# A change to a kernel

A Trainium2 kernel in Tile for eight cores. Each change is traced through the code before it is run; then its result is given, and at the end why.

## The inputs

From the reference program:

~~~python
D_MODEL = 1024
BATCH = 1
SEQ = 512
DEPTH = 1
CTX_LEN = 256
GRID_W = 64
D_SSD = 1024
SSD_HEAD_DIM = 64
SSD_HEADS = D_SSD // SSD_HEAD_DIM
SSD_GROUPS = 4
SSD_HPG = SSD_HEADS // SSD_GROUPS
SSD_STATE = 128
SSD_CONV = 5
SSD_CHUNK = 128
D_CONV = 1024
SC_WIDTH = 3
D_MIX = D_SSD + D_CONV
XBC_DIM = D_SSD + 2 * SSD_GROUPS * SSD_STATE
IN_COLS = D_SSD + XBC_DIM + 2 * SSD_HEADS + 3 * D_CONV
PEER_HEADS = 8
PEER_N_KEYS = 128
PEER_N_EXPERTS = PEER_N_KEYS * PEER_N_KEYS
PEER_TOPK = 16
PEER_QUERY_DIM = 256
PEER_HALF = PEER_QUERY_DIM // 2
PEER_BLOCK = 128
N_MOD = 6
EPS = 1e-6
kernel_name = "hymba_ssd_shortconv_peer_prefix_block"
_drawn_inputs = setup_float32
def setup_float32(seed: int = 0) -> dict:
    key = jax.random.key(0)
    ks = jax.random.split(key, 24)
    nrm = lambda k, shape, s: jax.random.normal(k, shape, jnp.float32) * s
    gain = lambda k, n: 1.0 + nrm(k, (DEPTH, n), 0.05)
    u = jax.random.uniform(ks[10], (DEPTH, 2, SSD_HEADS), jnp.float32)
    dt0 = jnp.exp(u * (np.log(0.1) - np.log(0.001)) + np.log(0.001)).astype(jnp.float32)
    dt_bias = dt0 + jnp.log(-jnp.expm1(-dt0))
    a_log = jnp.log(jax.random.uniform(ks[11], (DEPTH, 2, SSD_HEADS), jnp.float32, 1.0, 16.0))
    return {
        'x': nrm(ks[0], (BATCH, SEQ, D_MODEL), 1.0),
        'c': nrm(ks[1], (BATCH, D_MODEL), 1.0),
        'ctx': nrm(ks[2], (BATCH, CTX_LEN, D_MODEL), 1.0),
        'c_ctx': nrm(ks[3], (D_MODEL,), 1.0),
        'w_ada': nrm(ks[4], (DEPTH, D_MODEL, N_MOD * D_MODEL), 0.5 * D_MODEL ** -0.5),
        'b_ada': nrm(ks[5], (DEPTH, N_MOD * D_MODEL), 0.02),
        'g_pre_mix': gain(ks[6], D_MODEL),
        'g_post_mix': gain(ks[7], D_MODEL),
        'g_pre_ffn': gain(ks[8], D_MODEL),
        'g_post_ffn': gain(ks[9], D_MODEL),
        'w_in': nrm(ks[12], (DEPTH, D_MODEL, IN_COLS), D_MODEL ** -0.5),
        'ssd_conv_w': nrm(ks[13], (DEPTH, SSD_CONV, XBC_DIM), SSD_CONV ** -0.5),
        'ssd_conv_b': nrm(ks[14], (DEPTH, XBC_DIM), 0.02),
        'ssd_dt_bias': dt_bias,
        'ssd_a_log': a_log,
        'ssd_d': 1.0 + nrm(ks[15], (DEPTH, SSD_HEADS), 0.1),
        'ssd_norm_g': gain(ks[16], D_SSD),
        'sc_conv_w': nrm(ks[17], (DEPTH, SC_WIDTH, D_CONV), SC_WIDTH ** -0.5),
        'sc_norm_g': gain(ks[18], D_CONV),
        'w_out': nrm(ks[19], (DEPTH, D_MIX, D_MODEL), D_MIX ** -0.5),
        'peer_w_q': nrm(ks[20], (DEPTH, D_MODEL, PEER_HEADS * PEER_QUERY_DIM), D_MODEL ** -0.5),
        'peer_keys': nrm(ks[21], (DEPTH, PEER_HEADS, 2, PEER_N_KEYS, PEER_HALF), PEER_HALF ** -0.5),
        'peer_u': nrm(ks[22], (DEPTH, PEER_N_EXPERTS, D_MODEL), D_MODEL ** -0.5),
        'peer_v': nrm(ks[23], (DEPTH, PEER_N_EXPERTS, D_MODEL), D_MODEL ** -0.5),
    }
def setup_float32(seed=0):
    import zlib
    import numpy as np
    out = dict(_drawn_inputs(seed))
    spreads = {}
    factors = {'g_post_ffn': 3.797}
    for name, (base, spread) in spreads.items():
        noise = np.random.default_rng([zlib.crc32(name.encode()), seed]).standard_normal(out[name].shape)
        drawn = base * np.exp(spread * noise) if base else spread * noise
        out[name] = __import__('jax').numpy.asarray(drawn.astype(out[name].dtype))
    for name, factor in factors.items():
        out[name] = (out[name] * factor).astype(out[name].dtype)
    return out
def setup_inputs():
    return {k: jnp.asarray(v).astype(jnp.bfloat16) for k, v in setup_float32(0).items()}
~~~

## The kernel

This version passes the check below. Parts that the changes do not touch are left out, as marked.

~~~python
import concourse.bass as bass
from concourse import mybir
DBG = None
F32 = mybir.dt.float32
F16 = mybir.dt.float16
BF = mybir.dt.bfloat16
U16 = mybir.dt.uint16
AF = mybir.ActivationFunctionType
OP = mybir.AluOpType
AX = mybir.AxisListType
GROUPS = [list(range(8))]
EPS = 1e-6
NEG = -3.0e38
LNEXP = "natural_log_exp_and_others"
def input_shard_spec():
    e = ("core_a", "core_b", "hbm")
    return {
        "peer_w_q": (None, None, e),
        "peer_keys": (None, e, None, None, None),
        "peer_u": (None, e, None),
        "peer_v": (None, e, None),
    }
def kernel(tc, ins, outs):
    nc = tc.nc
    V, S, P, T, Y = nc.vector, nc.scalar, nc.gpsimd, nc.tensor, nc.sync
    ds = bass.ds
    pid = nc.partition_id()
    def dump(name, ap, shape=None):
        if DBG is None:
            return
        t = nc.dram_tensor("dbg_" + name, list(ap.shape), ap.dtype)
        DBG["dbg_" + name] = 1
        Y.dma_start(out=t[:], in_=ap)
    def tt(out, a, b, op, e=V):
        return e.tensor_tensor(out=out, in0=a, in1=b, op=op)
    def ts(out, a, s1, op0, s2=None, op1=None, e=V, **k):
        if op1 is None:
            return e.tensor_scalar(out=out, in0=a, scalar1=s1, scalar2=None, op0=op0, **k)
        return e.tensor_scalar(out=out, in0=a, scalar1=s1, scalar2=s2, op0=op0, op1=op1, **k)
    def stt(out, a, s, b, op0, op1, **k):
        return V.scalar_tensor_tensor(out=out, in0=a, scalar=s, in1=b, op0=op0, op1=op1, **k)
    def act(out, a, f, **k):
        return S.activation(out=out, in_=a, func=f, **k)
    def bc(ap, shape):
        return ap.broadcast_to(shape)
    def sync(a, b, why):
        tc.add_manual_dep(getattr(a, "ins", a), getattr(b, "ins", b).name,
                          mybir.DependencyInfo(mybir.DependencyClass.Sync, mybir.DependencyReason.DATA), reason=why)
    def settab(name):
        S.preload_act_table_set(name)
    actt = act
# ... lines 52 to 55 left out
    ET = mybir.EngineType
    with ExitStack() as st:
# ... lines 58 to 60 left out
        def K(shape, dt, name):
            return keep.tile(shape, dt, name=name)
        def PS(shape, dt, tag, bufs):
            return ps.tile(shape, dt, tag=tag, bufs=bufs, name=tag)
        mid = tc.sbuf_pool(name="mid", bufs=1)
        midp = mid.__enter__()
        def M(shape, dt, name, **k):
            return midp.tile(shape, dt, name=name, **k)
        bulk = []
        def ld(e, out, in_, depth=2, after=None):
            i = e.dma_start(out=out, in_=in_)
            if len(bulk) >= depth:
                sync(i, bulk[-depth], "load pacing")
            if after is not None:
                sync(i, after, "an exchange goes first")
            bulk.append(i)
        cc16 = M([16, 128], BF, "cc16")
        Y.dma_start(out=cc16[0:8, :], in_=ins["c"][0].rearrange("(k p) -> k p", p=128))
        S.dma_start(out=cc16[8:16, :], in_=ins["c_ctx"].rearrange("(k p) -> k p", p=128))
        settab(LNEXP)
        xb = M([128, 6, 1024], BF, "xb")
        Y.dma_start(out=xb[:, 2:4, :], in_=x[0, 256:512].rearrange("(t p) d -> p t d", p=128))
        Y.dma_start(out=xb[:, 0:2, :], in_=x[0, 0:256].rearrange("(t p) d -> p t d", p=128))
        wadaA = M([128, 8, 256], BF, "wadaA")
        Y.dma_start(out=wadaA[:], in_=w_ada[:, :, ds(pid * 256, 256)])
        bulk.append(Y.dma_start(out=xb[:, 4:6, :], in_=ctx[0].rearrange("(t p) d -> p t d", p=128)))
        idf = K([128, 128], F32, "idf")
        P.memset(idf[:], 0.0)
        P.affine_select(out=idf[:], in_=idf[:], pattern=[[-1, 128]], base=0, channel_multiplier=1,
                        compare_op=OP.not_equal, fill=1.0)
        vr = M([128, 128], BF, "vr")
        V.memset(vr[:], 0.0)
        eps = K([128, 1], F32, "eps")
# ... lines 94 to 99 left out
        V.tensor_copy(out=idb[:], in_=idf[:])
        idh = K([128, 128], F16, "idh")
        V.tensor_copy(out=idh[:], in_=idf[:])
# ... lines 103 to 105 left out
        P.dma_start(out=vr[0:5, :], in_=cw[:, ds(pid * 128, 128)])
        P.dma_start(out=vr[5:10, :], in_=cw[:, ds(hp * 128 + 1024, 128)])
        P.dma_start(out=vr[10:15, :], in_=cw[:, ds(hp * 128 + 1536, 128)])
        P.dma_start(out=vr[15:16, :], in_=cb_[:, ds(pid * 128, 128)])
        P.dma_start(out=vr[16:17, :], in_=cb_[:, ds(hp * 128 + 1024, 128)])
        P.dma_start(out=vr[17:18, :], in_=cb_[:, ds(hp * 128 + 1536, 128)])
        P.dma_start(out=vr[18:21, :], in_=ins["sc_conv_w"][0][:, ds(pid * 128, 128)])
        Y.dma_start(out=vr[24:32, :], in_=ins["g_pre_mix"].rearrange("o (k p) -> (o k) p", p=128))
        Y.dma_start(out=vr[40:88, :], in_=ins["b_ada"].rearrange("o (k p) -> (o k) p", p=128))
        win = M([128, 8, 7, 128], BF, "win")
        wdt = M([128, 8, 32], BF, "wdt")
        def ldseg(i, off, after=None):
            ld(Y, win[:, :, i, :], w_in[:, :, ds(off, 128)], 2, after)
        ldseg(1, pid * 128 + 1024)
        dtb = M([128, 2, 2], BF, "dtb")
        Y.dma_start(out=dtb[:], in_=ins["ssd_dt_bias"][0][:, ds(pid * 2, 2)].unsqueeze(0).broadcast_to([128, 2, 2]))
        alog = M([128, 2, 2], BF, "alog")
        Y.dma_start(out=alog[:], in_=ins["ssd_a_log"][0][:, ds(pid * 2, 2)].unsqueeze(0).broadcast_to([128, 2, 2]))
        dsk = M([128, 2], BF, "dsk")
        Y.dma_start(out=dsk[:], in_=ins["ssd_d"][:, ds(pid * 2, 2)].broadcast_to([128, 2]))
        pcT = PS([128, 16], BF, "B", 2)
        T.transpose(out=pcT[:], in_=cc16[:], identity=idb[0:16, 0:16])
        cx = M([128, 16], F32, "cx")
        V.tensor_copy(out=cx[:], in_=pcT[:])
# ... lines 130 to 132 left out
        V.reciprocal(out=ec[:], in_=ec[:])
# ... lines 134 to 137 left out
        V.tensor_copy(out=csil[:, 0:2, :], in_=pc2)
        tt(cres[:], pc2, csil[:, 0:2, :], OP.subtract)
        V.tensor_copy(out=csil[:, 2:4, :], in_=cres[:])
# ... lines 141 to 145 left out
        def squares(t):
            j1 = M([128, 1024], BF, "junkA", tag="T2", bufs=1)
            act(j1[:], xb[:, t, :], AF.Square, accum_out=ssx[:, t:t + 1])
            j2 = M([128, 1024], BF, "junkV", tag="T1", bufs=1)
            stt(j2[:], xb[:, t + 1, :], 1.0, xb[:, t + 1, :], OP.mult, OP.mult, accum_out=ssx[:, t + 1:t + 2])
        def scales(t):
            sl = slice(t, t + 2)
            actt(rx[:, sl], ssx[:, sl], AF.Ln, scale=1.0 / 1024, bias=eps[:])
            actt(rx[:, sl], rx[:, sl], AF.Exp, scale=-0.5)
            for a in (t, t + 1):
                ts(dr[:, a, 0, :], idh[:], rx[:, a:a + 1], OP.mult)
            V.tensor_copy(out=r16[:, sl], in_=rx[:, sl])
            tt(rl[:, sl], rx[:, sl], r16[:, sl], OP.subtract)
            for a in (t, t + 1):
                ts(dr[:, a, 1, :], idh[:], rl[:, a:a + 1], OP.mult)
        hT = M([128, 8, 768], F16, "hT")
        ptk = {}
        def trans(k, t0, dst, toff, first, last, zs=(0, 1)):
            for z in zs:
                for t in (t0, t0 + 1):
                    T.matmul(out=dst[:, t - toff, :], lhsT=xb[:, t, 128 * k:128 * k + 128], rhs=dr[:, t, z, :],
                             start=(first and z == 0 and t == t0), stop=(last and z == 1 and t == t0 + 1),
                             skip_group_check=True)
        def ada_mm(w, nb, tag="B", bufs=2):
            pm = PS([128, nb, 4], F32, tag, bufs)
            for j in range(nb):
                for k in range(8):
                    T.matmul(out=pm[:, j, :], lhsT=w[:, k, 128 * j:128 * j + 128], rhs=csil[:, :, k],
                             start=(k == 0), stop=(k == 7))
            return pm
        def ada_ag(pm, nb, name, stream):
            tmp = M([128, nb, 2], F32, name + "t")
            V.tensor_copy(out=tmp[:], in_=pm[:, :, 2:4])
            snd = M([128, nb, 2], F32, name)
            ev = tt(snd[:], pm[:, :, 0:2], tmp[:], OP.add)
            rcv = M([128, 8, nb * 2], F32, name + "r")
            with tc.collective(replica_groups=GROUPS, shared_outs=[rcv[:]], sems=1, stream=stream) as c:
                inc = c.remote_dma_broadcast_einops(rcv[:], snd[:].rearrange("p a b -> p (a b)"), remote_sem=c.sems[0],
                                                    repeat="R p f -> S p R f")
                c.wait_inc(c.sems[0], inc, acquire=[rcv[:]])
            return rcv[:].rearrange("p r (j c) -> p (r j) c", c=2), ev
        for k, tg in enumerate(("A", "A", "A", "C", "U", "S")):
# ... lines 188 to 202 left out
        ldseg(6, pid * 128 + 5152)
        ldseg(4, pid * 128 + 3104)
        ldseg(0, pid * 128)
        wadaB = M([128, 8, 512], BF, "wadaB")
        for h in range(2):
            ld(Y, wadaB[:, :, 256 * h:256 * h + 256], w_ada[:, :, ds(pid * 512 + 2048 + 256 * h, 256)], 2)
        vr2 = M([40, 128], BF, "vr2")
        for i, nm in enumerate(("g_pre_ffn", "ssd_norm_g", "sc_norm_g", "g_post_mix", "g_post_ffn")):
            Y.dma_start(out=vr2[8 * i:8 * i + 8, :], in_=ins[nm].rearrange("o (k p) -> (o k) p", p=128))
        kn = M([128, 2, 128], BF, "kn")
        ld(Y, kn[:], ins["peer_keys"][0].rearrange("h o n d -> n (h o) d"), 2)
        xo = M([64, 1024], BF, "xo")
        Y.dma_start(out=xo[:], in_=x[0, ds(pid * 64, 64), :])
        wq = K([128, 8, 256], BF, "wq")
        ld(Y, wq[:], ins["peer_w_q"][0].rearrange("(k p) n -> p k n", p=128), 2)
        wo = M([128, 16, 1024], BF, "wo")
        wov = ins["w_out"][0].rearrange("(s p) n -> p s n", p=128)
        uT = K([128, 16, 8, 128], BF, "uT")
        uraw = uT[:].rearrange("p i k e -> p i (k e)")
        uv = ins["peer_u"][0].rearrange("(i p) d -> p i d", p=128)
        for i in (4, 5, 6, 7, 0, 1, 2, 3):
            ld(Y, wo[:, 2 * i:2 * i + 2, :], wov[:, 2 * i:2 * i + 2, :], 2)
        def ldu(i, after=None):
            ld(Y, uraw[:, 2 * i:2 * i + 2, :], uv[:, 2 * i:2 * i + 2, :], 2, after)
        for i in range(6):
# ... lines 228 to 235 left out
        T.transpose(out=pvr[:], in_=vr[:], identity=idb[:])
        vec = K([128, 128], F32, "vec")
        V.tensor_copy(out=vec[:, 0:88], in_=pvr[:, 0:88])
# ... lines 239 to 248 left out
        tt(shA[:], modA[:, 0:8, :], bc(bc2[:, 0:8], [128, 8, 2]), OP.add)
        def hevac(k, sl, src, c):
            if k % 2 == 0:
                act(hT[:, k, sl], src, AF.Identity, scale=gsA[:, k, c:c + 1], bias=shA[:, k, c:c + 1])
            else:
                ts(hT[:, k, sl], src, gsA[:, k, c:c + 1], OP.mult, shA[:, k, c:c + 1], OP.add)
        for k in range(8):
            hevac(k, slice(0, 512), ptk[k][:].rearrange("p a b -> p (a b)"), 0)
        def tri(name, op, sgn, dt):
            t = M([128, 128], dt, name)
            P.affine_select(out=t[:], in_=ones[:], pattern=[[-sgn, 128]], base=0, channel_multiplier=sgn,
                            compare_op=op, fill=0.0)
            return t
# ... lines 262 to 266 left out
        def mkdiag(js):
            for j in js:
                c_ = j if j < 15 else j + 3
                ts(diag[:, j, :], idb[:], vec[:, c_:c_ + 1], OP.mult)
# ... lines 271 to 284 left out
        def ctx_trans(k):
            pt = PS([128, 2, 2, 128], F32, "B", 2)
            for a in range(2):
                trans(k + a, 4, pt[:, a], 4, a == 0, a == 1)
            for a in range(2):
                hevac(k + a, slice(512, 768), pt[:, a].rearrange("p a b -> p (a b)"), 1)
        def proj(seg, lat):
            pp = PS([128, 512 if lat else 256], F32, "A", 3)
            for k in range(8):
                T.matmul(out=pp[:], lhsT=win[:, k, seg, :], rhs=hT[:, k, 0:512] if lat else hT[:, k, 512:768],
                         start=(k == 0), stop=(k == 7))
            return pp
        raws, rawcs = {}, {}
        def rawlat(seg):
            raws[seg] = raw = M([128, 8, 68], F16, f"raw{seg}")
            P.memset(raw[:, :, 0:2], 0.0)
            P.memset(raw[:, :, 66:68], 0.0)
            pp = proj(seg, True)
            act(raw[:, :, 2:66], pp[:].rearrange("p (r t) -> p r t", r=8), AF.Identity)
        def rawctx(seg):
            rawcs[seg] = rawc = M([128, 260], F16, f"rawc{seg}")
            P.memset(rawc[:, 0:2], 0.0)
            P.memset(rawc[:, 258:260], 0.0)
            ppc = proj(seg, False)
            V.tensor_copy(out=rawc[:, 2:258], in_=ppc[:])
# ... lines 310 to 336 left out
        V.tensor_copy(out=ah[:], in_=a4f)
# ... lines 338 to 343 left out
        def decay1(d, h):
            pEs[d, h] = pE = PS([128, 4, 128], F32, "CU"[h], 1)
            for c in range(4):
                j = 4 * c + 2 * d + h
                T.matmul(out=pE[:, c, :], lhsT=bc(ah[:, j:j + 1], [128, 128]), rhs=tr16[d][0][:],
                         start=(c == 0), stop=False, skip_group_check=True)
                T.matmul(out=pE[:, c, :], lhsT=bc(al[:, j:j + 1], [128, 128]), rhs=tr16[d][1][:],
                         start=False, stop=(c == 3), skip_group_check=True)
            Eds[d, h] = Ee = M([128, 512], F16, f"Ee{d}{h}")
            actt(Ee[:], pE[:].rearrange("p c l -> p (c l)"), AF.Exp)
        def decay2(d, h):
            pE = pEs[d, h]
            T.matmul(out=pE[:], lhsT=idb[:], rhs=bc(mk[d][:].unsqueeze(1), [128, 4, 128]), start=False, stop=True,
                     skip_group_check=True)
            L = M([128, 4, 128], F16, f"L{d}{h}")
            for c in range(4):
                j = 4 * c + 2 * d + h
                actt(L[:, c, :], pE[:, c, :], AF.Exp, bias=ncs[:, d, j:j + 1])
            Lds[d, h] = L
# ... lines 363 to 391 left out
        V.tensor_copy(out=gc[:], in_=pgc[:])
# ... lines 393 to 395 left out
        T.transpose(out=pvr2[:], in_=vr2[:], identity=idb[0:40, 0:40])
        V.tensor_copy(out=vec[:, 88:128], in_=pvr2[:])
# ... lines 398 to 401 left out
        V.tensor_copy(out=kT[:], in_=pk[:])
# ... lines 403 to 406 left out
        V.tensor_copy(out=xoT[:], in_=pxo[:])
# ... lines 408 to 410 left out
        gb = M([128, 512], F32, "gb", tag="T4", bufs=1)
        scT = M([128, 512], F16, "scT")
        yallA = M([128, 8, 64], F16, "yallA")
        yallB = M([128, 8, 64], F16, "yallB")
        def a2a(dst, src, stream):
            with tc.collective(replica_groups=GROUPS, shared_outs=[dst], sems=1, stream=stream) as c:
                inc = c.remote_dma_broadcast_einops(dst, src, remote_sem=c.sems[0], rearrange="R p S f -> S p R f")
                c.wait_inc(c.sems[0], inc, acquire=[dst])
        settab("silu_and_others")
        cT = {}
# ... lines 421 to 433 left out
        zs = M([128, 512], F32, "zs")
# ... lines 435 to 458 left out
        S.copy(out=cb16[:], in_=pcb[:])
        py = PS([128, 512], F32, "S", 1)
        T.matmul(out=py[:], lhsT=diag[:, 18, :], rhs=xsT[:, 0:512], start=True, stop=False, skip_group_check=True)
# ... lines 462 to 470 left out
        def gate_x(d, h):
            Mx = M([128, 512], F16, f"Mx{d}{h}")
            tt(Mx[:], cb16[:], Lds[d, h][:].rearrange("p c l -> p (c l)"), OP.mult)
            Mxs[d, h] = Mx
        def ydiag(d, h):
            for c in range(4):
                sl = slice(128 * c, 128 * c + 128)
                T.matmul(out=py[64 * h:64 * h + 64, sl], lhsT=xdt[:, c, d, h, :], rhs=Mxs[d, h][:, sl], start=False,
                         stop=False, skip_group_check=True)
        def yinter(d, h, c, last=False):
            sl = slice(128 * c, 128 * c + 128)
            T.matmul(out=py[64 * h:64 * h + 64, sl], lhsT=hen[:, d, c, 64 * h:64 * h + 64], rhs=Css[d, h][:, sl],
                     start=False, stop=last, skip_group_check=True)
        def states(i):
            pSs[i] = pS = PS([128, 2, 128], F32, "BABAA"[i], 2 if "BABAA"[i] == "B" else 3)
            for d, sq in ((0, fseq), (1, bseq)):
                t = sq[i]
                T.matmul(out=pS[:, d, :], lhsT=btok[:, t, :], rhs=xw[:, t, d].rearrange("p h f -> p (h f)"),
                         start=True, stop=True)
        def step(i):
            pS = pSs[i]
            for d, sq in ((0, fseq), (1, bseq)):
                if i == 0:
                    V.tensor_copy(out=hst[:, d], in_=pS[:, d])
                    continue
                for h in range(2):
                    hs = slice(64 * h, 64 * h + 64)
                    stt(hst[:, d, hs], hst[:, d, hs], edv[:, 2, sq[i], d, h:h + 1], pS[:, d, hs], OP.mult, OP.add)
                act(hen[:, d, sq[i + 1], :], hst[:, d, :], AF.Identity)
# ... lines 500 to 508 left out
        psc = PS([128, 512], F32, "U", 1)
# ... lines 510 to 522 left out
            for h in range(2):
                yinter(d, h, c)
        ydiag(1, 0)
        for d, c in ((0, 2), (1, 1)):
            for h in range(2):
                yinter(d, h, c)
        tt(scT[:], psc[:], gb[:], OP.mult)
        a2a(yallB[:], scT[:].rearrange("p (s f) -> p s f", s=8), "s0")
        ydiag(1, 1)
        for d, c in ((0, 3), (1, 0)):
            for h in range(2):
                yinter(d, h, c, d == 1 and h == 1)
        yg = M([128, 512], F16, "yg")
        evY = tt(yg[:], py[:], zs[:], OP.mult)
        a2a(yallA[:], yg[:].rearrange("p (s f) -> p s f", s=8), "s2")
        settab(LNEXP)
        dump("hT", hT[:])
        dump("xsT", xsT[:])
        dump("BT", BT[:])
        dump("CT", CT[:])
        dump("yg", yg[:])
        dump("scT", scT[:])
        pus = {}
        def ub(i, tag):
            pus[i] = pu = PS([128, 8, 128], BF, tag, {"A": 3, "U": 1, "C": 1, "B": 2}[tag])
            for k in range(8):
                T.transpose(out=pu[:, k, :], in_=uT[:, i, k, :], identity=idb[:])
        def ue(i, e):
            if e == "D":
                return V.tensor_copy(out=uT[:, i], in_=pus[i][:])
            return S.copy(out=uT[:, i], in_=pus[i][:])
        ysq = M([128, 2, 8, 64], BF, "ysq")
        Rr = M([128, 7, 64], F32, "Rr")
        yn = M([128, 16, 64], F16, "yn")
        yscA = M([128, 8, 64], F32, "yscA", tag="T3", bufs=1)
        yscB = M([128, 8, 64], F32, "yscB", tag="T4", bufs=1)
        pmix = [PS([128, 4, 64], F32, "S", 1), PS([128, 4, 64], F32, "C", 1)]
        blk = [128, 8, 64]
        def over(ap):
            return bc(ap.unsqueeze(2), blk)
        def mix(order, first=-1, last=-1, bs=range(8)):
            for s in order:
                for b in bs:
                    T.matmul(out=pmix[b // 4][:, b % 4, :], lhsT=wo[:, s, 128 * b:128 * b + 128], rhs=yn[:, s, :],
                             start=(s == first and b % 4 == 0), stop=(s == last and b % 4 == 3), skip_group_check=True)
        def inv_rms(j, src, lhs, n):
            pm = PS([128, n, 64], F32, "B", 2)
            for i, s_ in enumerate(src):
                T.matmul(out=pm[:], lhsT=lhs, rhs=s_, start=(i == 0), stop=(i == len(src) - 1))
            return pm
        def inv_rms2(j, pm, n):
            sl = Rr[:, j:j + n, :]
            actt(sl, pm[:], AF.Ln, bias=eps[:])
            actt(sl, sl, AF.Exp, scale=-0.5)
        ub(0, "A")
        ub(1, "A")
        tt(yscB[:], yallB[:], over(vec[:, 104:112]), OP.mult)
        act(ysq[:, 1], yallB[:], AF.Square)
        pmb = inv_rms(4, [ysq[:, 1, j:j + 1, :] for j in range(8)], onb[:, 1, :], 1)
        inv_rms2(4, pmb, 1)
        mB = M([128, 32], F32, "mB")
        tt(mB[:], modB[:, :, 0], bada[:, 16:48], OP.add)
        s2 = M([128, 8], F32, "s2")
        stt(s2[:], mB[:, 16:24], 1.0, vec[:, 88:96], OP.add, OP.mult)
        gg = M([128, 2, 8], F32, "gg")
        tt(gg[:, 0, :], mB[:, 0:8], vec[:, 112:120], OP.mult)
        tt(gg[:, 1, :], mB[:, 24:32], vec[:, 120:128], OP.mult)
        pr32 = K([32, 32], F32, "pr32")
        tt(pr32[:, 0:16], idf[0:32, 0:16], idf[0:32, 16:32], OP.add, e=P)
        P.tensor_copy(out=pr32[:, 16:32], in_=pr32[:, 0:16])
        P.tensor_scalar(out=pr32[:], in0=pr32[:], scalar1=1.0 / 1024.0, scalar2=None, op0=OP.mult)
        ggs = M([128, 8], F16, "ggs")
        V.tensor_copy(out=ggs[:], in_=gg[:, 1, :])
        evY = tt(yn[:, 8:16, :], yscB[:], bc(Rr[:, 4:5, :], blk), OP.mult)
        for i in range(6, 8):
            ldu(i, evY if i == 6 else None)
        ub(2, "A")
        ub(3, "U")
        gt1 = K([128, 512], F32, "gt1")
        pg = PS([128, 512], F32, "B", 2)
        for b in range(4):
# ... lines 604 to 607 left out
        mix(range(8, 12), first=8)
# ... lines 609 to 629 left out
        hblk = [128, 4, 64]
        def overh(ap, h):
            return bc(ap[:, hb[h]].unsqueeze(2), hblk)
        act(sqx[:, 0, 0:4], pmix[0][:], AF.Square)
# ... lines 634 to 640 left out
        ub(6, "A")
        ub(7, "U")
        ub(8, "C")
        tt(mg[:], mg[:], bc(Rr[:, 5:6, :], blk), OP.mult)
        for h in range(2):
            tt(x1[:, hb[h]], mg[:, hb[h]], xoT[:, hb[h]], OP.add)
        ue(5, "A")
        for h in range(2):
            act(sqx[:, 1, hb[h]], x1[:, hb[h]], AF.Square)
        xs2 = M([128, 8, 64], F32, "xs2", tag="T2", bufs=1)
        tt(xs2[:], x1[:], over(s2[:]), OP.mult)
        ub(9, "A")
        pm2 = inv_rms(6, [sqx[:, 1, b:b + 1, :] for b in range(8)], onb[:, 1, :], 1)
        inv_rms2(6, pm2, 1)
        ue(7, "D")
        ue(8, "D")
        h2f = M([128, 8, 64], F32, "h2f")
        h2s = K([128, 8, 64], F16, "h2s")
        h2l = K([128, 8, 64], F16, "h2l")
        for h in range(2):
            tt(xs2[:, hb[h]], xs2[:, hb[h]], bc(Rr[:, 6:7, :], hblk), OP.mult)
            tt(h2s[:, hb[h]], xs2[:, hb[h]], overh(mB[:, 8:16], h), OP.add)
        ue(6, "A")
        ue(9, "A")
        ub(10, "U")
        ub(11, "C")
        ub(12, "A")
        ub(13, "B")
        ub(14, "B")
        ub(15, "A")
        ue(10, "D")
        ue(11, "A")
        ue(12, "D")
        tt(h2f[:], xs2[:], over(mB[:, 8:16]), OP.add)
        tt(h2l[:], h2f[:], h2s[:], OP.subtract)
        ue(13, "A")
        ue(14, "D")
        evU = ue(15, "D")
        mid.__exit__(None, None, None)
        late = st.enter_context(tc.sbuf_pool(name="late", bufs=1, reuse_waits="tile"))
        def Lt(shape, dt, name, **k):
            return late.tile(shape, dt, name=name, **k)
        h2a = Lt([128, 8, 8, 64], F16, "h2a")
        h2b = Lt([128, 8, 8, 64], F16, "h2b", tag="X8", bufs=2)
        pieces = [(z, dst[:, :, h], src[:, h]) for z, dst, src in ((0, h2a, h2s), (1, h2b, h2l)) for h in hb]
        with tc.collective(replica_groups=GROUPS, shared_outs=[h2a[:], h2b[:]], sems=4, stream="s0") as c:
            incs = []
            for j, (z, dst, src) in enumerate(pieces):
# ... lines 689 to 691 left out
            for j, (z, dst, src) in enumerate(pieces):
                c.wait_inc(c.sems[j], incs[j], acquire=[dst])
        io16 = Lt([128, 128, 16], BF, "io16")
        P.iota(out=io16[:], pattern=[[1, 128], [0, 16]], base=0, channel_multiplier=0, allow_small_or_imprecise_dtypes=True)
        ior = Lt([128, 16, 4], BF, "ior")
        P.iota(out=ior[:], pattern=[[1, 16], [0, 4]], base=0, channel_multiplier=0, allow_small_or_imprecise_dtypes=True)
        settab("gelu_apprx_tanh_and_others")
        vt = Lt([128, 16, 1024], BF, "vt")
        vv = ins["peer_v"][0].rearrange("(i p) d -> p i d", p=128)
        for q in range(8):
            ld(Y, vt[:, 2 * q:2 * q + 2, :], vv[:, 2 * q:2 * q + 2, :], 1, evU if q == 0 else None)
        xt1 = Lt([64, 8, 128], F32, "xt1")
        for h in range(2):
            pxt = PS([64, 4, 128], F32, "SU"[h], 1)
            for b in range(4):
                T.transpose(out=pxt[:, b, :], in_=x1[:, 4 * h + b, :], identity=idf[:])
            if h == 0:
                V.tensor_copy(out=xt1[:, 0:4], in_=pxt[:])
            else:
                S.copy(out=xt1[:, 4:8], in_=pxt[:])
        xf = Lt([32, 4, 512], F32, "xf")
        GF = Lt([32, 512], F32, "GF")
        for h in range(2):
            Y.dma_start(out=GF[16 * h:16 * h + 16, :], in_=gt1[64 * h:64 * h + 16, :])
            for ch in range(4):
                Y.dma_start(out=xf[16 * h:16 * h + 16, ch, :],
                            in_=xt1[16 * ch:16 * ch + 16, 4 * h:4 * h + 4, :].rearrange("t b f -> t (b f)"))
        qh = Lt([128, 2, 512], F16, "qh")
        ql = Lt([128, 2, 512], F16, "ql")
        sv = Lt([128, 4, 2, 16], F32, "sv")
        si = Lt([128, 4, 2, 16], U16, "si")
        pqs = {}
        def queries(g, o, z, ks=range(8)):
            if z == 0 and ks[0] == 0:
                pqs[g, o] = PS([128, 256], F32, "A", 3)
            for k in ks:
                T.matmul(out=pqs[g, o][:], lhsT=wq[:, k, 128 * o:128 * o + 128], rhs=(h2a, h2b)[z][:, 4 * g:4 * g + 4, k, :],
                         start=(z == 0 and k == 0), stop=(z == 1 and k == 7))
        def qsplit(g, o):
            sl = slice(256 * g, 256 * g + 256)
            act(qh[:, o, sl], pqs[g, o][:], AF.Identity)
            tt(ql[:, o, sl], pqs[g, o][:], qh[:, o, sl], OP.subtract)
        psss = {}
        def scores(g):
            psss[g] = pss = PS([128, 2, 2, 128], F32, "B", 2)
            for o in range(2):
                for a in range(2):
                    t = 2 * g + a
                    for z, qq in ((0, qh), (1, ql)):
                        T.matmul(out=pss[:, a, o, :], lhsT=qq[:, o, 128 * t:128 * t + 128], rhs=kT[:, o, :],
                                 start=(z == 0), stop=(z == 1))
        def top(g, a, o):
            q = 2 * g + a
            s_ = psss[g][:, a, o, :]
            w_ = Lt([128, 128], F32, "s2w", bufs=2)
            V.max(out=sv[:, q, o, 0:8], in_=s_)
            V.max_index(out=si[:, q, o, 0:8], in_max=sv[:, q, o, 0:8], in_values=s_)
            V.match_replace(out=w_[:], in_to_replace=sv[:, q, o, 0:8], in_values=s_, imm_value=NEG)
            V.max(out=sv[:, q, o, 8:16], in_=w_[:])
            V.max_index(out=si[:, q, o, 8:16], in_max=sv[:, q, o, 8:16], in_values=w_[:])
        ga = Lt([128, 16, 512], BF, "ga")
        def acts(i, between=()):
            pa = PS([128, 8, 64], F32, "A", 3)
            for k in range(8):
                if k == 4:
                    for b_ in between:
                        b_()
                T.matmul(out=pa[:], lhsT=uT[:, i, k, :], rhs=h2a[:, :, k, :], start=(k == 0), stop=(k == 7))
            actt(ga[:, i, :], pa[:].rearrange("p r f -> p (r f)"), AF.Gelu_apprx_tanh)
        for ks in (range(0, 4), range(4, 8)):
            for g, o in ((0, 0), (0, 1), (1, 0)):
                queries(g, o, 0, ks)
        for o in range(2):
            queries(0, o, 1)
            qsplit(0, o)
        queries(1, 0, 1)
        scores(0)
        queries(1, 1, 0)
        queries(1, 1, 1)
        top(0, 0, 0)
        qsplit(1, 0)
        top(0, 0, 1)
# ... lines 774 to 806 left out
        V.tensor_copy(out=cf[:], in_=ci[:])
        ab = Lt([128, 2, 64], F32, "ab")
        V.tensor_copy(out=ab[:], in_=cab[:])
# ... lines 810 to 815 left out
        ijv = ij[:].rearrange("p z k q -> p z q k")
        def qk(ap):
            return ap.rearrange("p (q k) -> p q k", q=4)
        stt(tq[:, 0, :], cf[:], -65.0, m2[:], OP.add, OP.mult)
# ... lines 820 to 825 left out
        V.tensor_copy(out=sib[:].rearrange("p z r q -> p q z r"), in_=si[:])
# ... lines 827 to 840 left out
        V.reciprocal(out=ce[:, 1, :], in_=ce[:, 1, :])
# ... lines 842 to 844 left out
        V.reduce_sum(out=zz[:], in_=ce4, axis=AX.X)
        V.reciprocal(out=zz[:], in_=zz[:])
# ... lines 847 to 856 left out
        pTb = Lt([128, 3, 64], BF, "pTb")
        with tc.collective(replica_groups=GROUPS, shared_outs=[pTb[:]], sems=1, stream="s0") as c:
            inc = c.remote_dma_broadcast_einops(pTb[:], pks[:], remote_sem=c.sems[0], rearrange="R p S z f -> S (R p) z f")
            c.wait_inc(c.sems[0], inc, acquire=[pTb[:]])
        dump("pT", pTb[:])
        NCH = 4
        TC = 64 // NCH
        ohs, grvs, Ws, pps, rsds = {}, {}, {}, {}, {}
        def onehots(ch):
            oa = Lt([128, 128, TC], BF, "oa", bufs=2)
            ob = Lt([128, 128, TC], BF, "ob", bufs=2)
            sh = [128, 128, TC]
            def col(z):
                return bc(pTb[:, z, TC * ch:TC * ch + TC].unsqueeze(1), sh)
            tt(ob[:], col(1), io16[:], OP.is_equal)
            tt(oa[:], col(0), io16[:], OP.is_equal)
            tt(oa[:], oa[:], col(2), OP.mult)
            ohs[ch] = (oa, ob)
        gsds = {}
        def gquad(ch, n):
            oa, ob = ohs[ch]
            if n == 0:
                gsds[ch] = Lt([128, 8, 16, TC], BF, "gsd", tag="X4", bufs=2)
            t0 = 4 * n
            pG = PS([128, 4, 8, 16], F32, "B", 2)
            for tq_ in range(4):
                T.matmul(out=pG[:, tq_].rearrange("p s i -> p (s i)"), lhsT=ob[:, :, t0 + tq_], rhs=oa[:, :, t0 + tq_],
                         start=True, stop=True)
            S.copy(out=gsds[ch][:, :, :, t0:t0 + 4].rearrange("p s i t -> p t s i"), in_=pG[:])
        def gsend(ch):
            gsd = gsds[ch]
            grv = Lt([128, 8, 16, TC], BF, "grv", bufs=3)
            with tc.collective(replica_groups=GROUPS, shared_outs=[grv[:]], sems=1, stream="s0") as c:
                inc = c.remote_dma_broadcast_einops(grv[:].rearrange("p s i t -> p s (i t)"),
                                                    gsd[:].rearrange("p s i t -> p s (i t)"), remote_sem=c.sems[0],
                                                    rearrange="R p S f -> S p R f")
                c.wait_inc(c.sems[0], inc, acquire=[grv[:]])
            grvs[ch] = grv
        gav = ga[:].rearrange("p i (r f) -> p i r f", r=8)
        def weigh(ch, parts=1):
            Ws[ch] = W = Lt([128, 16, 8, TC], BF, "W", bufs=2)
            gr = grvs[ch][:].rearrange("p r i t -> p i r t")
            n = 16 // parts
            for i0 in range(0, 16, n):
                sl = slice(i0, i0 + n)
                tt(W[:, sl], gav[:, sl, :, ch * TC:ch * TC + TC], gr[:, sl], OP.mult)
        def values(ch, hf, between=()):
            if hf == 0:
                pps[ch] = Lt([128, 1024], BF, "pp", bufs=2)
            W, pp = Ws[ch], pps[ch]
            po = PS([128, 512], F32, "CU"[hf], 1)
            for i in range(16):
                if i % 4 == 2 and i // 4 < len(between):
                    between[i // 4]()
                T.matmul(out=po[:], lhsT=W[:, i].rearrange("p r t -> p (r t)"), rhs=vt[:, i, 512 * hf:512 * hf + 512],
                         start=(i == 0), stop=(i == 15))
            V.tensor_copy(out=pp[:, 512 * hf:512 * hf + 256], in_=po[:, 0:256])
            S.copy(out=pp[:, 512 * hf + 256:512 * hf + 512], in_=po[:, 256:512])
        def gather(ch):
            pp = pps[ch]
            rsds[ch] = rsd = Lt([32, 512], BF, "rsd", bufs=2)
            with tc.collective(replica_groups=GROUPS, shared_outs=[rsd[:]], shared_ins=[pp[:]], sems=1, stream="s1") as c:
                inc = 0
                for hf in range(2):
                    inc += c.remote_dma_broadcast_einops(
                        rsd[16 * hf:16 * hf + 16, :], pp[:, 512 * hf:512 * hf + 512],
                        remote_sem=c.sems[0], reduce="R (S t) f -> S t f", op=OP.add)
                c.wait_inc(c.sems[0], inc, acquire=[rsd[:]], acquire_for_writing=[pp[:]])
        fins = {}
        def final1(ch):
            rsd = rsds[ch]
            jk = Lt([32, 512], BF, "jkf", bufs=2)
            sq = Lt([32, 1], F32, "sqf", bufs=2)
            act(jk[:], rsd[:], AF.Square, accum_out=sq[:])
            of = Lt([32, 512], F32, "of", bufs=2)
            tt(of[:], rsd[:], GF[:], OP.mult)
            fins[ch] = of, sq
        def final2(ch):
            of, sq = fins[ch]
            pr3 = PS([32, 1], F32, "S", 1)
            T.matmul(out=pr3[:], lhsT=pr32[:], rhs=sq[:], start=True, stop=True)
            r3 = Lt([32, 1], F32, "r3", bufs=2)
            actt(r3[:], pr3[:], AF.Ln, bias=eps[0:32])
            actt(r3[:], r3[:], AF.Exp, scale=-0.5)
            ob16 = Lt([32, 512], BF, "ob16", bufs=2)
            stt(ob16[:], of[:], r3[:], xf[:, ch, :], OP.mult, OP.add)
            fin = Lt([32, 8, 512], BF, "fin", tag="X8", bufs=2)
            with tc.collective(replica_groups=GROUPS, shared_outs=[fin[:]], sems=1, stream="s2") as c:
                inc = c.remote_dma_broadcast_einops(fin[:], ob16[:], remote_sem=c.sems[0], repeat="R p f -> S p R f")
                c.wait_inc(c.sems[0], inc, acquire=[fin[:]])
            ov = outs[0][0].rearrange("(r c t) (h f) -> c h t r f", r=8, c=NCH, h=2)
            for h in range(2):
                (Y if h == 0 or ch < 3 else S).dma_start(out=ov[ch, h], in_=fin[16 * h:16 * h + 16])
        def quads(ch):
            return [lambda n=n: gquad(ch, n) for n in range(4)]
        acts(11)
        acts(12)
        onehots(0)
        acts(13)
        gquad(0, 0)
        gquad(0, 1)
        onehots(1)
        acts(14, [lambda: gquad(0, 2), lambda: gquad(0, 3)])
        gsend(0)
        acts(15, [lambda: gquad(1, 0), lambda: gquad(1, 1)])
        onehots(2)
        weigh(0, 2)
        values(0, 0, quads(1)[2:])
        gsend(1)
        onehots(3)
        weigh(1)
        settab(LNEXP)
        values(0, 1, quads(2))
        gsend(2)
        gather(0)
        values(1, 0, quads(3))
        gsend(3)
        weigh(2)
        values(1, 1)
        gather(1)
        values(2, 0)
        final1(0)
        weigh(3)
        values(2, 1, [lambda: None, lambda: final2(0)])
        gather(2)
        values(3, 0)
        final1(1)
        values(3, 1, [lambda: None, lambda: final2(1)])
        gather(3)
        final1(2)
        final2(2)
        final1(3)
        final2(3)
~~~

## The check

Each version is built for the chip and then run in the instruction-level simulator with its race detector on. The run must end, and the outputs must be finite and agree with the reference within bounds. A version can fail by a data race, a semaphore race, a deadlock, NaN or inf, wrong values, a read of memory that it has not written, or a refusal by the build. The simulator fills memory that was never written with NaN and refuses most reads of bytes that still belong to an earlier tile. Tile gives a tile its slot at its first write; tiles of one tag take their slots in the order in which the code first writes them, while other ready work may be reordered; a deadlock over slots is found when the kernel is built.

## Change 1, to the kernel above

~~~diff
--- before.py
+++ after.py
@@ -212,7 +212,8 @@
         kn = M([128, 2, 128], BF, "kn")
         ld(Y, kn[:], ins["peer_keys"][0].rearrange("h o n d -> n (h o) d"), 2)
         xo = M([64, 1024], BF, "xo")
-        Y.dma_start(out=xo[:], in_=x[0, ds(pid * 64, 64), :])
+        for c in range(4):
+            Y.dma_start(out=xo[16 * c:16 * c + 16, :], in_=x[0, ds(pid * 16 + 128 * c, 16), :])
         wq = K([128, 8, 256], BF, "wq")
         ld(Y, wq[:], ins["peer_w_q"][0].rearrange("(k p) n -> p k n", p=128), 2)
         wo = M([128, 16, 1024], BF, "wo")
@@ -526,16 +527,20 @@
         for d, c in ((0, 2), (1, 1)):
             for h in range(2):
                 yinter(d, h, c)
-        tt(scT[:], psc[:], gb[:], OP.mult)
+        def by_owner(ap):
+            return ap.rearrange("p (s c t) -> p c s t", s=8, c=4)
+        def by_token(ap):
+            return ap.rearrange("p (c s t) -> p c s t", s=8, c=4)
+        tt(by_owner(scT[:]), by_token(psc[:]), by_token(gb[:]), OP.mult)
         a2a(yallB[:], scT[:].rearrange("p (s f) -> p s f", s=8), "s0")
         ydiag(1, 1)
         for d, c in ((0, 3), (1, 0)):
             for h in range(2):
                 yinter(d, h, c, d == 1 and h == 1)
         yg = M([128, 512], F16, "yg")
-        evY = tt(yg[:], py[:], zs[:], OP.mult)
+        evY = tt(by_owner(yg[:]), by_token(py[:]), by_token(zs[:]), OP.mult)
         a2a(yallA[:], yg[:].rearrange("p (s f) -> p s f", s=8), "s2")
-        settab(LNEXP)
+        settab("abs_reciprocal_sqrt_and_small")
         dump("hT", hT[:])
         dump("xsT", xsT[:])
         dump("BT", BT[:])
@@ -544,7 +549,7 @@
         dump("scT", scT[:])
         pus = {}
         def ub(i, tag):
-            pus[i] = pu = PS([128, 8, 128], BF, tag, {"A": 3, "U": 1, "C": 1, "B": 2}[tag])
+            pus[i] = pu = PS([128, 8, 128], BF, tag, {"A": 3, "U": 1, "C": 1, "B": 2, "S": 1}[tag])
             for k in range(8):
                 T.transpose(out=pu[:, k, :], in_=uT[:, i, k, :], identity=idb[:])
         def ue(i, e):
@@ -571,9 +576,7 @@
                 T.matmul(out=pm[:], lhsT=lhs, rhs=s_, start=(i == 0), stop=(i == len(src) - 1))
             return pm
         def inv_rms2(j, pm, n):
-            sl = Rr[:, j:j + n, :]
-            actt(sl, pm[:], AF.Ln, bias=eps[:])
-            actt(sl, sl, AF.Exp, scale=-0.5)
+            act(Rr[:, j:j + n, :], pm[:], AF.Abs_reciprocal_sqrt, bias=eps[:])
         ub(0, "A")
         ub(1, "A")
         tt(yscB[:], yallB[:], over(vec[:, 104:112]), OP.mult)
@@ -587,10 +590,14 @@
         gg = M([128, 2, 8], F32, "gg")
         tt(gg[:, 0, :], mB[:, 0:8], vec[:, 112:120], OP.mult)
         tt(gg[:, 1, :], mB[:, 24:32], vec[:, 120:128], OP.mult)
-        pr32 = K([32, 32], F32, "pr32")
-        tt(pr32[:, 0:16], idf[0:32, 0:16], idf[0:32, 16:32], OP.add, e=P)
-        P.tensor_copy(out=pr32[:, 16:32], in_=pr32[:, 0:16])
-        P.tensor_scalar(out=pr32[:], in0=pr32[:], scalar1=1.0 / 1024.0, scalar2=None, op0=OP.mult)
+        s16 = K([128, 16], F32, "s16")
+        V.reduce_sum(out=s16[:], in_=idf[:].rearrange("p (r t) -> p t r", r=8), axis=AX.X)
+        pr64 = K([64, 4, 16], F32, "pr64")
+        P.tensor_scalar(out=pr64[:], in0=bc(s16[0:64].unsqueeze(1), [64, 4, 16]), scalar1=1.0 / 1024.0, scalar2=None, op0=OP.mult)
+        selq = K([128, 4, 4, 16], BF, "selq")
+        P.memset(selq[:], 0.0)
+        for q in range(4):
+            P.tensor_copy(out=selq[:, q, q, :], in_=s16[:])
         ggs = M([128, 8], F16, "ggs")
         V.tensor_copy(out=ggs[:], in_=gg[:, 1, :])
         evY = tt(yn[:, 8:16, :], yscB[:], bc(Rr[:, 4:5, :], blk), OP.mult)
@@ -650,6 +657,7 @@
         xs2 = M([128, 8, 64], F32, "xs2", tag="T2", bufs=1)
         tt(xs2[:], x1[:], over(s2[:]), OP.mult)
         ub(9, "A")
+        ub(10, "S")
         pm2 = inv_rms(6, [sqx[:, 1, b:b + 1, :] for b in range(8)], onb[:, 1, :], 1)
         inv_rms2(6, pm2, 1)
         ue(7, "D")
@@ -662,18 +670,17 @@
             tt(h2s[:, hb[h]], xs2[:, hb[h]], overh(mB[:, 8:16], h), OP.add)
         ue(6, "A")
         ue(9, "A")
-        ub(10, "U")
-        ub(11, "C")
-        ub(12, "A")
-        ub(13, "B")
+        ub(11, "U")
+        ub(12, "C")
+        ub(13, "A")
         ub(14, "B")
-        ub(15, "A")
+        ub(15, "B")
         ue(10, "D")
-        ue(11, "A")
-        ue(12, "D")
+        ue(13, "A")
+        ue(11, "D")
         tt(h2f[:], xs2[:], over(mB[:, 8:16]), OP.add)
         tt(h2l[:], h2f[:], h2s[:], OP.subtract)
-        ue(13, "A")
+        ue(12, "A")
         ue(14, "D")
         evU = ue(15, "D")
         mid.__exit__(None, None, None)
@@ -709,13 +716,13 @@
                 V.tensor_copy(out=xt1[:, 0:4], in_=pxt[:])
             else:
                 S.copy(out=xt1[:, 4:8], in_=pxt[:])
-        xf = Lt([32, 4, 512], F32, "xf")
-        GF = Lt([32, 512], F32, "GF")
-        for h in range(2):
-            Y.dma_start(out=GF[16 * h:16 * h + 16, :], in_=gt1[64 * h:64 * h + 16, :])
+        xf = Lt([64, 4, 256], F32, "xf")
+        GF = Lt([64, 256], F32, "GF")
+        for q in range(4):
+            Y.dma_start(out=GF[16 * q:16 * q + 16, :], in_=gt1[16 * q + 32 * (q // 2):16 * q + 32 * (q // 2) + 16, 256 * (q % 2):256 * (q % 2) + 256])
             for ch in range(4):
-                Y.dma_start(out=xf[16 * h:16 * h + 16, ch, :],
-                            in_=xt1[16 * ch:16 * ch + 16, 4 * h:4 * h + 4, :].rearrange("t b f -> t (b f)"))
+                Y.dma_start(out=xf[16 * q:16 * q + 16, ch, :],
+                            in_=xt1[16 * ch:16 * ch + 16, 2 * q:2 * q + 2, :].rearrange("t b f -> t (b f)"))
         qh = Lt([128, 2, 512], F16, "qh")
         ql = Lt([128, 2, 512], F16, "ql")
         sv = Lt([128, 4, 2, 16], F32, "sv")
@@ -761,10 +768,12 @@
         for ks in (range(0, 4), range(4, 8)):
             for g, o in ((0, 0), (0, 1), (1, 0)):
                 queries(g, o, 0, ks)
+        for g, o in ((0, 0), (0, 1), (1, 0)):
+            queries(g, o, 1, range(0, 4))
         for o in range(2):
-            queries(0, o, 1)
+            queries(0, o, 1, range(4, 8))
             qsplit(0, o)
-        queries(1, 0, 1)
+        queries(1, 0, 1, range(4, 8))
         scores(0)
         queries(1, 1, 0)
         queries(1, 1, 1)
@@ -862,16 +871,18 @@
         NCH = 4
         TC = 64 // NCH
         ohs, grvs, Ws, pps, rsds = {}, {}, {}, {}, {}
-        def onehots(ch):
-            oa = Lt([128, 128, TC], BF, "oa", bufs=2)
-            ob = Lt([128, 128, TC], BF, "ob", bufs=2)
+        def onehots(ch, parts=(0, 1)):
+            if 0 in parts:
+                ohs[ch] = (Lt([128, 128, TC], BF, "oa", bufs=2), Lt([128, 128, TC], BF, "ob", bufs=2))
+            oa, ob = ohs[ch]
             sh = [128, 128, TC]
             def col(z):
                 return bc(pTb[:, z, TC * ch:TC * ch + TC].unsqueeze(1), sh)
-            tt(ob[:], col(1), io16[:], OP.is_equal)
-            tt(oa[:], col(0), io16[:], OP.is_equal)
-            tt(oa[:], oa[:], col(2), OP.mult)
-            ohs[ch] = (oa, ob)
+            if 0 in parts:
+                tt(ob[:], col(1), io16[:], OP.is_equal)
+                tt(oa[:], col(0), io16[:], OP.is_equal)
+            if 1 in parts:
+                tt(oa[:], oa[:], col(2), OP.mult)
         gsds = {}
         def gquad(ch, n):
             oa, ob = ohs[ch]
@@ -912,41 +923,59 @@
                          start=(i == 0), stop=(i == 15))
             V.tensor_copy(out=pp[:, 512 * hf:512 * hf + 256], in_=po[:, 0:256])
             S.copy(out=pp[:, 512 * hf + 256:512 * hf + 512], in_=po[:, 256:512])
+        def vquarter(ch, q, tag, n, between=()):
+            po = PS([128, 256], F32, tag, n)
+            for i in range(16):
+                if i % 4 == 2 and i // 4 < len(between):
+                    between[i // 4]()
+                T.matmul(out=po[:], lhsT=Ws[ch][:, i].rearrange("p r t -> p (r t)"), rhs=vt[:, i, 256 * q:256 * q + 256],
+                         start=(i == 0), stop=(i == 15))
+            V.tensor_copy(out=pps[ch][:, 256 * q:256 * q + 256], in_=po[:])
         def gather(ch):
             pp = pps[ch]
-            rsds[ch] = rsd = Lt([32, 512], BF, "rsd", bufs=2)
+            rsds[ch] = rsd = Lt([64, 256], BF, "rsd", bufs=2)
             with tc.collective(replica_groups=GROUPS, shared_outs=[rsd[:]], shared_ins=[pp[:]], sems=1, stream="s1") as c:
-                inc = 0
-                for hf in range(2):
-                    inc += c.remote_dma_broadcast_einops(
-                        rsd[16 * hf:16 * hf + 16, :], pp[:, 512 * hf:512 * hf + 512],
-                        remote_sem=c.sems[0], reduce="R (S t) f -> S t f", op=OP.add)
+                inc = c.remote_dma_broadcast_einops(rsd[:], pp[:], remote_sem=c.sems[0],
+                                                    reduce="R (S t) (q f) -> S (q t) f", op=OP.add, sizes=dict(t=16, q=4))
                 c.wait_inc(c.sems[0], inc, acquire=[rsd[:]], acquire_for_writing=[pp[:]])
+        rv = Lt([128, 1024], BF, "rv")
+        pieces = {}
+        def spread(ch, q0, q1):
+            pp = pps[ch]
+            sl = slice(256 * q0, 256 * q1)
+            with tc.collective(replica_groups=GROUPS, shared_outs=[rv[:, sl]], sems=1, stream="s%d" % (0 if q0 != 2 else 1)) as c:
+                inc = c.remote_dma_broadcast_einops(rv[:, sl], pp[:, sl], remote_sem=c.sems[0],
+                                                    rearrange="R (S t) f -> S (R t) f", sizes=dict(t=16))
+                c.wait_inc(c.sems[0], inc, acquire=[rv[:, sl]])
+        def rsum(ch, q0, q1):
+            if q0 == 0:
+                rsds[ch] = PS([64, 256], F32, "C", 1)
+            for q in range(q0, q1):
+                T.matmul(out=rsds[ch][:], lhsT=selq[:, q].rearrange("p a t -> p (a t)"), rhs=rv[:, 256 * q:256 * q + 256],
+                         start=(q == 0), stop=(q == 3))
         fins = {}
         def final1(ch):
             rsd = rsds[ch]
-            jk = Lt([32, 512], BF, "jkf", bufs=2)
-            sq = Lt([32, 1], F32, "sqf", bufs=2)
+            jk = Lt([64, 256], BF, "jkf", bufs=2)
+            sq = Lt([64, 1], F32, "sqf", bufs=2)
             act(jk[:], rsd[:], AF.Square, accum_out=sq[:])
-            of = Lt([32, 512], F32, "of", bufs=2)
+            of = Lt([64, 256], F32, "of", bufs=2)
             tt(of[:], rsd[:], GF[:], OP.mult)
             fins[ch] = of, sq
         def final2(ch):
             of, sq = fins[ch]
-            pr3 = PS([32, 1], F32, "S", 1)
-            T.matmul(out=pr3[:], lhsT=pr32[:], rhs=sq[:], start=True, stop=True)
-            r3 = Lt([32, 1], F32, "r3", bufs=2)
-            actt(r3[:], pr3[:], AF.Ln, bias=eps[0:32])
-            actt(r3[:], r3[:], AF.Exp, scale=-0.5)
-            ob16 = Lt([32, 512], BF, "ob16", bufs=2)
+            pr3 = PS([64, 1], F32, "S", 1)
+            T.matmul(out=pr3[:], lhsT=pr64[:].rearrange("p a t -> p (a t)"), rhs=sq[:], start=True, stop=True)
+            r3 = Lt([64, 1], F32, "r3", bufs=2)
+            act(r3[:], pr3[:], AF.Abs_reciprocal_sqrt, bias=eps[0:64])
+            ob16 = Lt([64, 256], BF, "ob16", bufs=2)
             stt(ob16[:], of[:], r3[:], xf[:, ch, :], OP.mult, OP.add)
-            fin = Lt([32, 8, 512], BF, "fin", tag="X8", bufs=2)
+            fin = Lt([128, 1024], BF, "fin", bufs=2)
             with tc.collective(replica_groups=GROUPS, shared_outs=[fin[:]], sems=1, stream="s2") as c:
-                inc = c.remote_dma_broadcast_einops(fin[:], ob16[:], remote_sem=c.sems[0], repeat="R p f -> S p R f")
+                inc = c.remote_dma_broadcast_einops(fin[:], ob16[:], remote_sem=c.sems[0], repeat="R (q t) f -> S (R t) (q f)",
+                                                    sizes=dict(q=4))
                 c.wait_inc(c.sems[0], inc, acquire=[fin[:]])
-            ov = outs[0][0].rearrange("(r c t) (h f) -> c h t r f", r=8, c=NCH, h=2)
-            for h in range(2):
-                (Y if h == 0 or ch < 3 else S).dma_start(out=ov[ch, h], in_=fin[16 * h:16 * h + 16])
+            Y.dma_start(out=outs[0][0][128 * ch:128 * ch + 128, :], in_=fin[:])
         def quads(ch):
             return [lambda n=n: gquad(ch, n) for n in range(4)]
         acts(11)
@@ -959,13 +988,14 @@
         acts(14, [lambda: gquad(0, 2), lambda: gquad(0, 3)])
         gsend(0)
         acts(15, [lambda: gquad(1, 0), lambda: gquad(1, 1)])
-        onehots(2)
+        onehots(2, (0,))
         weigh(0, 2)
+        onehots(2, (1,))
         values(0, 0, quads(1)[2:])
         gsend(1)
         onehots(3)
         weigh(1)
-        settab(LNEXP)
+        settab("abs_reciprocal_sqrt_and_small")
         values(0, 1, quads(2))
         gsend(2)
         gather(0)
@@ -980,10 +1010,16 @@
         values(2, 1, [lambda: None, lambda: final2(0)])
         gather(2)
         values(3, 0)
+        spread(3, 0, 2)
         final1(1)
-        values(3, 1, [lambda: None, lambda: final2(1)])
-        gather(3)
+        vquarter(3, 2, "U", 1, [lambda: None, lambda: final2(1)])
+        spread(3, 2, 3)
+        vquarter(3, 3, "B", 2)
+        spread(3, 3, 4)
         final1(2)
         final2(2)
+        rsum(3, 0, 2)
+        rsum(3, 2, 3)
+        rsum(3, 3, 4)
         final1(3)
         final2(3)
~~~

### Trace

1. Hunks in order.
- `xo`: four 16-row loads replace one 64-row load.
- `scT`, `yg`: written through `by_owner`/`by_token` views of `psc`, `py`, `gb`, `zs`.
- The table set becomes `abs_reciprocal_sqrt_and_small`; `inv_rms2` is one activation.
- `ub` gains tag "S"; blocks 10 to 13 and 15 change tags, and the evacuation order of blocks 11 to 13 changes.
- `pr32` becomes `s16`, `pr64`, `selq` in the keep pool.
- `xf`, `GF` become 64 rows by 256 columns.
- `queries` for z=1 are split by `ks`; `onehots` is split in parts.
- New `vquarter`, `spread`, `rsum`, `rv`; `gather` uses one einops call.
- `final1`, `final2`, `fin` and the store take new shapes; the tail is reordered.

2. Token order. Does every user agree on the new ownership? Owner s, chunk c, row t is to be token 128c+16s+t. `by_token` splits a natural index as (c s t): s=3, c=2, t=5 reads column 256+48+5=309. `by_owner` writes column 64*3+16*2+5=229, inside owner 3's 64 columns. The first, s=c=t=0, maps 0 to 0; the last maps 511 to 511. `xo` row 16c+t loads `pid * 16 + 128 * c`, and for pid 3, c 2, t 5 that is 309, at local row 37 = 229-192. They match.

3. In the later phase, chunk `ch` takes local columns `TC * ch` to `TC * ch + TC`, which are c=ch. The value rows are `(r t)`, so row 16r+t of chunk ch is token 128ch+16r+t. The store is `outs[0][0][128 * ch:128 * ch + 128, :]` from `fin[(R t)]`, the same order. Routing between owners carries the local 64 positions unread, so the permutation does not matter there.

4. Operands of the two strided multiplies: `psc` and `py` are PSUM, `gb` and `zs` SBUF, so one PSUM input each; the outputs are F16 in SBUF. Legal, with 4-D views of equal shape [128,4,8,16].

5. `inv_rms2`: is the result the same? The old pair gives exp(-0.5 ln(m+eps)); the new gives 1/sqrt|m+eps|, with m a mean of squares. Positive argument, no singularity. The Trainium skill's ScalarE page warns of `Rsqrt` and `Reciprocal` accuracy; it does not name this function. Its output scales activations, and a small table error is tolerable beside bf16. A function outside the loaded set would give garbage, but the same page says a back-end pass puts a load before every activation that needs one.

6. `ub(10, "S")`: the "S" bank was held by `pmix[0]`. Is it read afterwards? `mg` is normalised in place by `tt(mg[:], mg[:], ...)` above it, and `x1` comes from `mg`; the printed later lines read no `pmix`. The lines that fill `mg` are left out but lie above. `pus[10]` is 8*128*2 = 2048 bytes, one bank, freed by `ue(10, "D")` before `pxt` on "S".

7. Blocks 11 to 15: "U" was freed by `ue(7, "D")`, "C" by `ue(8, "D")`, "A" has three slots with `ue(5)`, `ue(6)`, `ue(9)` already written, "B" has two with `pm2` consumed by `inv_rms2`. Every block 10 to 15 has exactly one `ue`: 10, 13, 11, 12, 14, 15. No slot needs an evacuation that is written behind its reuse.

8. `s16[p,t]` sums `idf[p, 16r+t]` over r: 1 where p%16==t. Writers of `idf` are far above. `pr64[p,a,t]` is s16/1024 for 64 rows; its product with `sq` sums the four quarters of one token: 4*256 = 1024 elements, a full mean. `selq[:, q, q, :]` is set for q 0..3 after the memset, same engine, and Tile orders it. GpSimd operands are all SBUF.

9. `GF` rows: q=0 reads `gt1` 0:16, q=1 reads 16:32, q=2 reads 64:80, q=3 reads 80:96; columns 0 or 256. Are rows 16:32 and 80:96 filled? The filling of `gt1` is in left-out lines. The tile is [128,512] and the old code read at stride 64, which fits halves of 64 equal rows; nothing printed contradicts it. This stays open. `xf` takes `xt1[16ch.., 2q:2q+2]`, columns 256q on, matching.

10. `queries`: allocation only for z=0 and `ks[0] == 0`. Group (0,0) runs z0 k0..3, z0 k4..7, z1 k0..3, z1 k4..7: sixteen matmuls, start at the first, stop at the last. (1,0) gets the same. Each [128,256] F32 tile has its own bank of tag "A", so no start flag clears another group's bits. The fourth, (1,1), waits for `qsplit(0, 0)`, written earlier.

11. `onehots(2, (0,))` then `(1,)`: the product by `col(2)` comes before `quads(2)` in `values(0, 1)`. Slots of `oa`/`ob` come from chunk 0, whose four `gquad` calls are above. Closed.

12. `gather`: (S t),(q f) to (q t),f moves q from columns to partitions. The DMA page warns that a non-leading dimension stepping partitions mis-addresses, if it were lowered as one pattern. Does it? The lowering inside `remote_dma_broadcast_einops` is not printed, so no fault can be stated from it. Index meaning: row 16q+t gets columns 256q..., consistent with `GF` and `xf`. `fin` inverts this: (q t) f to (R t)(q f), giving natural columns.

13. `spread`: chunk 3 only. `values(3, 0)` creates and writes columns 0:512 before `spread(3, 0, 2)`; `vquarter` q=2 writes 512:768 before its spread, q=3 likewise. `pps[3]` reuses the slot of `pps[1]`, which `gather(1)` acquires for writing. No `shared_ins` appears: the cores push from their own `pp`, as `a2a` does, so no peer reads it. The three `rv` slices are disjoint, each with its own semaphore and `acquire`.

14. `rsum`: rv row is 16R+t. `selq[:, q]` as [128,64] maps it to output row 16q+t and zeros elsewhere. q=0 starts, adding zeros to other rows; q=1, 2, 3 add. Result row 16q+t is the sum over R of columns 256q. All four matmuls write all 64 rows, so the bits are sound. Tag "C" was last `values(3, 0)`, evacuated. "U" for `vquarter` follows `values(2, 1)`; "B" follows the last `gquad`.

15. `final1(3)` reads `rsd` from PSUM on ScalarE and VectorE with SBUF partners; Tile serialises two engines in one bank. PSUM here has no later writer. Shapes [64,256] agree with `GF`, `of`, `jk`.

16. Space, late pool: `xf` -4, `GF` -1, `rsd` -1, `jkf` -1, `of` -2, `ob16` -1 KiB; `fin` +4, `rv` +2. Net -4 KiB. Keep grows by 704 bytes; the total cannot be formed.

17. Cycle check at the tail: all cores issue gather(2), spread, spread, spread in one order; `final2(2)` needs only gather(2), and `rsum` needs only the spreads written above. No wait points forward.

18. Forecast: no fault is found on the printed lines. The riskiest new access is the `rv` read by `rsum`, closed by `c.wait_inc(..., acquire=[rv[:, sl]])`. What remains open is `gt1` rows 16:32 and the lowering of the q-to-partition moves. A pass is expected.

Verdict before the run: it passes the check (chance of passing: 69 in 100).

### Result

The version passed the check.

## Why change 1 passed

A near version read memory that it had not written, or went out of bounds:

~~~text
concourse.bass_interp.WorkerFailure: Worker process crashed during simulation: 1 (exit code 1), 2 (exit code 1), 4 (exit code 1), 5 (exit code 1), 6 (exit code 1), 7 (exit code 1), 8 (exit code 1)
Worker 1 raised ValueError: fin_2097: access pattern [[16384, 8], [1, 16384]] at element offset 0, with 2-byte elements, spans bytes [0, 32768) of each partition, counted from the tensor's first byte there, but the tensor's bytes there are [0, 2048). On trn2 a run past the end does not wrap into the next partition: it lands on whatever is allocated after the tensor in the same one. Keep the access inside the tensor, or allocate one tensor that covers the whole range
[cut]
~~~

From that version to this one:

~~~diff
--- before.py
+++ after.py
@@ -213,5 +213,6 @@
         ld(Y, kn[:], ins["peer_keys"][0].rearrange("h o n d -> n (h o) d"), 2)
         xo = M([64, 1024], BF, "xo")
-        Y.dma_start(out=xo[:], in_=x[0, ds(pid * 64, 64), :])
+        for c in range(4):
+            Y.dma_start(out=xo[16 * c:16 * c + 16, :], in_=x[0, ds(pid * 16 + 128 * c, 16), :])
         wq = K([128, 8, 256], BF, "wq")
         ld(Y, wq[:], ins["peer_w_q"][0].rearrange("(k p) n -> p k n", p=128), 2)
@@ -527,5 +528,9 @@
             for h in range(2):
                 yinter(d, h, c)
-        tt(scT[:], psc[:], gb[:], OP.mult)
+        def by_owner(ap):
+            return ap.rearrange("p (s c t) -> p c s t", s=8, c=4)
+        def by_token(ap):
+            return ap.rearrange("p (c s t) -> p c s t", s=8, c=4)
+        tt(by_owner(scT[:]), by_token(psc[:]), by_token(gb[:]), OP.mult)
         a2a(yallB[:], scT[:].rearrange("p (s f) -> p s f", s=8), "s0")
         ydiag(1, 1)
@@ -534,5 +539,5 @@
                 yinter(d, h, c, d == 1 and h == 1)
         yg = M([128, 512], F16, "yg")
-        evY = tt(yg[:], py[:], zs[:], OP.mult)
+        evY = tt(by_owner(yg[:]), by_token(py[:]), by_token(zs[:]), OP.mult)
         a2a(yallA[:], yg[:].rearrange("p (s f) -> p s f", s=8), "s2")
         settab("abs_reciprocal_sqrt_and_small")
@@ -966,11 +971,10 @@
             ob16 = Lt([64, 256], BF, "ob16", bufs=2)
             stt(ob16[:], of[:], r3[:], xf[:, ch, :], OP.mult, OP.add)
-            fin = Lt([128, 4, 256], BF, "fin", bufs=2)
+            fin = Lt([128, 1024], BF, "fin", bufs=2)
             with tc.collective(replica_groups=GROUPS, shared_outs=[fin[:]], sems=1, stream="s2") as c:
-                inc = c.remote_dma_broadcast_einops(fin[:], ob16[:], remote_sem=c.sems[0], repeat="R (q t) f -> S (R t) q f",
+                inc = c.remote_dma_broadcast_einops(fin[:], ob16[:], remote_sem=c.sems[0], repeat="R (q t) f -> S (R t) (q f)",
                                                     sizes=dict(q=4))
                 c.wait_inc(c.sems[0], inc, acquire=[fin[:]])
-            ov = outs[0][0].rearrange("(r c t) d -> c r t d", r=8, c=NCH)
-            Y.dma_start(out=ov[ch], in_=fin[:].rearrange("(r t) q f -> r t (q f)", r=8))
+            Y.dma_start(out=outs[0][0][128 * ch:128 * ch + 128, :], in_=fin[:])
         def quads(ch):
             return [lambda n=n: gquad(ch, n) for n in range(4)]
~~~

The place most easily broken is the store of `fin`. The rule comes from the DMA page (the message says the same of a run past the end): an SBUF access pattern takes its partitions from dim 0, and later steps run on inside that partition.

In the near version owner r held tokens 64r to 64r+63, so a chunk's 128 rows went to eight separate places in the output. The store split the partition axis: `in_=fin[:].rearrange("(r t) q f -> r t (q f)", r=8)`. A row is 1024 elements, so r steps 16*1024 = 16384, and t with (q f) merges into one run of 16384: exactly `[[16384, 8], [1, 16384]]`, 32768 bytes per partition where the tensor has 2048.

Here `Y.dma_start(out=outs[0][0][128 * ch:128 * ch + 128, :], in_=fin[:])` keeps the 128 partitions whole in dim 0. It is right only because owner s now holds tokens 128c+16s+t. `by_owner`/`by_token` on `scT` and `yg`, and `ds(pid * 16 + 128 * c, 16)` for `xo`, establish that together; the residual and the mix output then name the same tokens. Changing only one of these would likely give wrong values (not run).

On a chip. No chip run of this version is shown, and a pass in the simulator leaves that open.

The trace in hindsight. The forecast was right. Steps 2 and 3 decided it: the map (s=3, c=2, t=5 gives token 309, column 229, local row 37) and the contiguous store recount correctly. But no step tested the store's partition pattern, where the near version broke; step 12 raised that rule only for the remote moves.

Step 17 is false in "`final2(2)` needs only gather(2)": with `bufs=2` its `fin` also needs the slot of `final2(0)`, and it reads `xf`, `GF` (through `of`) and `pr64`. Its next clause, that `rsum` "needs only the spreads written above", is false in the same way: `rsum` also reads `selq`, and its tile of tag "C" needs the bank that `values(3, 0)` used. The waits still point backward.

Step 9 rested on the left-out filling of `gt1`, step 12 on the unprinted lowering, step 6 partly on the left-out lines that fill `mg`, step 7 partly on the unprinted tag of block 5. The pass settles the doubts of 9 and 12 for the simulator only.

To carry over. When a change alters which rows go to DRAM in one DMA, check that the SBUF side's partitions stay whole in dim 0; if the token order is permuted to allow that, check every producer and the residual load for the same map.
